# A change to a kernel

A Trainium2 kernel in Tile. Each change is traced through the code before it is run; then its result is given, and at the end why.

## The inputs

From the reference program:

~~~python
D_MODEL = 1024
BATCH = 1
SEQ = 512
DEPTH = 2
HEAD_DIM = 64
N_Q_HEADS = 8
N_KV_HEADS = 2
GQA_GROUP = N_Q_HEADS // N_KV_HEADS
WINDOW = 128
ROPE_THETA = 10000.0
RET_HEADS = 4
RET_QK_DIM = 128
RET_V_DIM = 2 * RET_QK_DIM
RET_CHUNK = 128
RET_THETA = 10000.0
D_FF = 4 * D_MODEL
EPS = 1e-6
ATT_Q = N_Q_HEADS * HEAD_DIM
ATT_KV = N_KV_HEADS * HEAD_DIM
RET_QK = RET_HEADS * RET_QK_DIM
RET_V = RET_HEADS * RET_V_DIM
SPLIT_SIZES = (ATT_Q, ATT_KV, ATT_KV, RET_QK, RET_QK, RET_V, RET_V, D_MODEL, D_MODEL)
W_IN = sum(SPLIT_SIZES)
SPLIT_POINTS = tuple(int(v) for v in np.cumsum(SPLIT_SIZES)[:-1])
GRID_W = 64
CTX_LEN = 256
D_MIX = D_MODEL
D_MLSTM = D_MIX // 2
D_NA = D_MIX - D_MLSTM
H_MLSTM = D_MLSTM // HEAD_DIM
H_NA = D_NA // HEAD_DIM
N_GATE = 4 * H_MLSTM
D_IN = 4 * D_MLSTM + 3 * D_NA + N_GATE
MLSTM_CHUNK = 64
NA_ROWS_MAX = 8
NA_COLS = 16
D_FF_2 = 4 * D_MODEL
N_MOD = 6
ROPE_BASE = 10000.0
F_BIAS_LO = 3.0
F_BIAS_HI = 6.0
_drawn_inputs = setup_inputs
def setup_inputs(seed=0):
    out = dict(first_inputs(seed))
    for name, value in second_inputs(seed + 1).items():
        if name != "x":
            out[name + "_2"] = value
    return out
def setup_inputs(seed=0):
    import zlib
    import numpy as np
    out = dict(_drawn_inputs(seed))
    spreads = {}
    factors = {'sinks': 6.938,
     'norm1_g_2': 5.777,
     'mlstm_norm_g_2': 8.0,
     'rpb_2': 8.0,
     'norm2_g_2': 4.381,
     'final_g_2': 2.844}
    for name, (base, spread) in spreads.items():
        noise = np.random.default_rng([zlib.crc32(name.encode()), seed]).standard_normal(out[name].shape)
        drawn = base * np.exp(spread * noise) if base else spread * noise
        out[name] = jnp.asarray(drawn.astype(out[name].dtype))
    for name, factor in factors.items():
        out[name] = (out[name] * factor).astype(out[name].dtype)
    return out
~~~

## The kernel

This version passes the check below. Parts that the changes do not touch are left out, as marked.

~~~python
import itertools
import numpy as np
import concourse.bass as bass
from concourse import mybir
F32 = mybir.dt.float32
F32R = mybir.dt.float32r
AF = mybir.ActivationFunctionType
ALU = mybir.AluOpType
AX = mybir.AxisListType
PSUM = bass.MemoryType.PSUM
NEG = -1.0e30
EPS = 1e-6
T = 512
# ... lines 14 to 18 left out
def host_constants():
# ... lines 20 to 25 left out
    sgn = np.where((p % 64) < 32, -1.0, 1.0)
# ... lines 27 to 29 left out
    sgn = np.where(p % 2 == 0, -1.0, 1.0)
# ... lines 31 to 35 left out
    c["c_band"] = np.where((rel >= 0) & (rel < 128), 0.0, NEG).astype(np.float32)
# ... lines 37 to 39 left out
    d = np.where(i >= j, np.exp(lg[:, None, None] * np.maximum(i - j, 0)[None]), 0.0)
# ... lines 41 to 45 left out
    sgn = np.where((p % 64) < 32, -1.0, 1.0)
    c["c_axial"] = np.stack([np.cos(ang), np.sin(ang) * sgn[:, None]], 1).astype(np.float32)
    s = np.arange(128)[:, None]
    t = np.arange(128)[None]
    c["c_tri"] = np.stack([np.where(t >= s, 0.0, NEG), np.where(t <= s, 0.0, NEG)], 1).astype(np.float32)
    rst = np.ones((64, T))
    rst[:32, 0::128] = 0.0
    rst[32:, 127::128] = 0.0
    c["c_rst"] = rst.astype(np.float32)
    sel = np.zeros((64, 8, 128))
    for pr in range(4):
        for d in range(2):
            for m in range(128):
                sel[32 * d + 2 * pr + m // 64, 2 * pr + d, m] = 1.0
# ... lines 60 to 71 stand in the diff
    return c
def lay_out(a):
    r = np.pad(np.asarray(a), ((0, 0), (0, 0), (0, 0), (8, 8)))
    return np.ascontiguousarray(r[:, :, ::-1, ::-1])
def woven(main, nmain, side, nside):
    j = 0
    for i, _ in enumerate(main):
        while side is not None and j * nmain < (i + 1) * nside:
            j += 1
            if next(side, StopIteration) is StopIteration:
                side = None
        yield
    if side is not None:
        yield from side
def weave(main, nmain, side, nside):
    run(woven(main, nmain, side, nside))
def run(*gens):
    for g in gens:
        for _ in g:
            pass
def mesh(*parts):
    order = sorted(((i + 0.5) / n, k) for k, (_, n) in enumerate(parts) for i in range(n))
    for _, k in order:
# ... lines 95 to 103 left out
def chain(*gens):
    for g in gens:
        yield from g
# ... lines 107 to 111 left out
class Net:
# ... lines 113 to 118 left out
    def nm(self, base):
        self.n += 1
        return f"{base}_{self.n}"
    def pool(self, name, bufs=1, space=None):
        if space is None:
            return self.tc.tile_pool(name=name, bufs=bufs)
        return self.tc.tile_pool(name=name, bufs=bufs, space=space)
    def t(self, pool, shape, dt=F32, tag=None, bufs=None):
        tag = tag or self.nm("t")
        kw = {} if bufs is None else {"bufs": bufs}
        return pool.tile(shape, dt, name=self.nm(tag), tag=tag, **kw)
# ... lines 130 to 146 left out
    def split(self, src, n=T, into=None):
        nc = self.nc
        hi, lo = into or self.pair(n)
        nc.scalar.activation(hi, src, AF.Copy)
        nc.vector.tensor_tensor(lo, src, hi.bitcast(F32), op=ALU.subtract)
        return hi, lo
    def scaled_split(self, src, g):
        nc = self.nc
        hi, lo = self.pair(T)
        nc.scalar.activation(hi, src, AF.Copy, scale=g)
        nc.vector.scalar_tensor_tensor(lo, src, g, hi.bitcast(F32), op0=ALU.mult, op1=ALU.subtract)
        return hi, lo
# ... lines 159 to 163 left out
    def w_split(self, v, kt, cols, at=0):
        nc = self.nc
        hi = self.t(self.wp, [128, 1088], F32R, "whi", 3)
        lo = self.t(self.wp, [128, 1088], F32R, "wlo", 3)
        h = hi[:, at : at + kt * cols].rearrange("p (k c) -> p k c", k=kt)
        l = lo[:, at : at + kt * cols].rearrange("p (k c) -> p k c", k=kt)
        nc.scalar.activation(h, v, AF.Copy)
        nc.vector.tensor_tensor(l, v, h.bitcast(F32), op=ALU.subtract)
        return h, l
    def w_tiles(self, ap, kt, n=T):
        C = ap.shape[1]
        per = 2048 // (kt * 128)
        for c0 in range(0, C, per * 128):
            cols = min(per * 128, C - c0)
            v = self.w_load(ap[:, c0 : c0 + cols], kt, cols)
# ... lines 179 to 185 left out
    def gemm_t(self, w, xs, n, kt, order=None):
        wh, wl = w
        ps = self.ps("g")[:, :n]
        order = list(order or range(kt))
        for k in order:
            self.mm3(ps, wh[:, k], wl[:, k], xs[k][0], xs[k][1], k == order[0], k == order[-1])
        return ps
    def products(self, ap, xs, n, kt, sink, order=None, lead=False):
        tiles = enumerate(self.w_tiles(ap, kt, n) if hasattr(ap, "shape") else ap)
        if lead:
            (_, a), (_, b) = next(tiles), next(tiles)
            ps = [self.ps("g")[:, :n] for _ in range(2)]
            order = list(order or range(kt))
            for k in order:
                if k == order[kt // 2]:
                    yield
                for w, p in ((a, ps[0]), (b, ps[1])):
                    self.mm3(p, w[0][:, k], w[1][:, k], xs[k][0], xs[k][1], k == order[0], k == order[-1])
# ... lines 204 to 206 left out
        for i, w in tiles:
            sink(i, self.gemm_t(w, xs, n, kt, order))
            yield
    def tok_products(self, ap, xs, nb, evac):
# ... lines 211 to 217 left out
        for b in range(nb):
            ps = self.ps("g")[:, :cols]
            bs = slice(b * 128, (b + 1) * 128)
# ... lines 221 to 228 left out
    def sq_acc(self, acc, src, first, n=T, eng=None):
        nc = self.nc
        if first:
            nc.scalar.activation(acc, src, AF.Square)
        else:
            s = self.u(n)
            nc.scalar.activation(s, src, AF.Square)
            (eng or nc.vector).tensor_tensor(acc, acc, s, op=ALU.add)
    def rstd_cols(self, col, v, n):
# ... lines 238 to 240 left out
        V = nc.vector
        I32 = mybir.dt.int32
        V.tensor_scalar(m, v, 1.0 / n, EPS, op0=ALU.mult, op1=ALU.add)
        V.tensor_scalar(y.bitcast(I32), m.bitcast(I32), -0.5, 1597463007.0, op0=ALU.mult, op1=ALU.add)
        for i in range(3):
            V.tensor_tensor(t, y, y, op=ALU.mult)
            V.scalar_tensor_tensor(t, t, -0.5, m, op0=ALU.mult, op1=ALU.mult)
            V.scalar_tensor_tensor(col if i == 2 else y, t, 1.5, y, op0=ALU.add, op1=ALU.mult)
# ... lines 249 to 259 left out
    def rms_end(self, acc, square=False, n=T):
        nc = self.nc
        nb = n // 128
        ps = self.ps("t")
# ... lines 264 to 266 left out
        src = col
        if square:
            src = self.t(self.sp, [128, 4], F32, "rc2", 2)
            nc.vector.tensor_tensor(src, col, col, op=ALU.mult)
        pb = self.ps("t")
        self.bcast(pb, src, nb)
        row = self.u(n)
# ... lines 274 to 282 left out
    def load_tokens(self, ap, n):
        srcs = [[self.u(), self.u()] for _ in range(n // 128)]
# ... lines 285 to 288 left out
    def get_x(self, d, n=T):
        src = self.packed(n)
        xs = []
        for k in range(KT):
            xs.append(next(src))
# ... lines 294 to 298 left out
    def swap_dma(self, dst, src, kind):
        dma = self.nc.sync.dma_start
        if kind == 0:
            for b in range(4):
                dma(out=dst[32 * b : 32 * b + 32], in_=src[32 * (b ^ 1) : 32 * (b ^ 1) + 32])
        else:
            dma(out=dst[0:128:2], in_=src[1:128:2])
            dma(out=dst[1:128:2], in_=src[0:128:2])
    def rotate(self, ps, cos, sin, kind, scale=1.0):
        nc = self.nc
        z, zs = self.u(), self.u()
        nc.scalar.activation(z, ps, AF.Copy, scale=scale)
        self.swap_dma(zs, z, kind)
        nc.vector.tensor_tensor(z, z, cos, op=ALU.mult)
        nc.gpsimd.tensor_tensor(zs, zs, sin, op=ALU.mult)
        nc.vector.tensor_tensor(z, z, zs, op=ALU.add)
        return z
    def key_pairs(self, z, p0, n):
        nc = self.nc
        h2, l2 = self.pair(n)
        src = z[p0 : p0 + 64]
        nc.scalar.activation(h2[0:64], src, AF.Copy)
        nc.scalar.activation(h2[64:128], src, AF.Copy)
        same = h2[p0 : p0 + 64].bitcast(F32)
        nc.vector.tensor_tensor(l2[0:64], src, same, op=ALU.subtract)
        nc.vector.tensor_tensor(l2[64:128], src, same, op=ALU.subtract)
        return h2, l2
    def query_stack(self, z, p0, n, perm=None):
        nc = self.nc
        qs = self.u(n, F32R)
        o = 64 - p0
        src = z[p0 : p0 + 64]
        a, b = qs[p0 : p0 + 64], qs[o : o + 64]
        if perm is not None:
            src, a, b = perm(src, False), perm(a, True), perm(b, True)
        nc.scalar.activation(a, src, AF.Copy)
        nc.vector.tensor_tensor(b, src, a.bitcast(F32), op=ALU.subtract)
        return qs
    def consts(self):
        nc, A = self.nc, self.A
# ... lines 339 to 343 left out
    def attention(self, zq, zk, av, sink8, ao):
        nc = self.nc
        V = nc.vector
# ... lines 347 to 355 left out
        def scores(i):
# ... lines 357 to 361 left out
            S = self.ps("s").rearrange("p (j k) -> p j k", j=2)
            mx, den, nm = [self.t(self.bp, [128, 2], F32, tag, 4) for tag in ("mx", "den", "nm")]
            ss = self.u().rearrange("p (j k) -> p j k", j=2)
            for j in range(2):
                lq = qs[p][j][:, b * 128 : (b + 1) * 128]
                mm(out=S[:, j, :nk], lhsT=lq, rhs=kh[:, k0 : k0 + nk], start=True, stop=False)
                mm(out=S[:, j, :nk], lhsT=lq, rhs=kl[:, k0 : k0 + nk], start=False, stop=True)
            s8 = sink8[:, 2 * p : 2 * p + 2]
            for j in range(2):
                V.tensor_tensor_reduce(ss[:, j, :nk], S[:, j, :nk], self.band[:, 256 - nk :], 1.0,
                                       s8[:, j : j + 1], ALU.add, ALU.max, mx[:, j : j + 1])
            V.tensor_scalar(nm, mx, -0.125, None, op0=ALU.mult)
            V.tensor_tensor(mx, s8, mx, op=ALU.subtract)
            for j in range(2):
                nc.scalar.activation(ss[:, j, :nk], ss[:, j, :nk], AF.Exp, bias=nm[:, j : j + 1], scale=0.125,
                                     accum_out=den[:, j : j + 1])
            nc.scalar.activation(mx, mx, AF.Exp, scale=0.125)
            V.tensor_tensor(den, den, mx, op=ALU.add)
            V.reciprocal(den, den)
            nc.scalar.activation(ss[:, 0, :nk], ss[:, 0, :nk], AF.Copy, scale=den[:, 0:1])
            V.tensor_scalar(ss[:, 1, :nk], ss[:, 1, :nk], den[:, 1:2], None, op0=ALU.mult)
            units[i] = (nb, k0, ss)
        def turn(i):
# ... lines 385 to 390 left out
            P = self.u()
            if i % 2 == 0:
                nc.scalar.activation(P[:, : 256 * nb], pt[:, : 256 * nb], AF.Copy)
            else:
                V.tensor_copy(P[:, : 256 * nb], pt[:, : 256 * nb])
            units[i] = (nb, k0, P)
        def values(i):
            p, b = divmod(i, 4)
            nb, k0, P = units.pop(i)
# ... lines 400 to 402 left out
            for c in range(nb):
                for j in range(2):
                    mm(out=outs[p][64 * j : 64 * j + 64, 128 * b : 128 * b + 128], lhsT=av[:, k0 // 128 + c, g : g + 64],
                       rhs=P[:, (2 * c + j) * 128 : (2 * c + j + 1) * 128], start=c == 0, stop=c == nb - 1)
# ... lines 407 to 409 left out
    def retention(self, h, q, k, v, gate, rt):
        nc = self.nc
        sm = []
        for jb in range(4):
            n = T - 128 * jb
            ps = self.ps("s")
            js = slice(128 * jb, 128 * jb + 128)
# ... lines 417 to 422 left out
        for e in range(2):
# ... lines 424 to 428 left out
            nc.scalar.activation(r, ps, AF.Copy)
# ... lines 430 to 432 left out
            if e:
                nc.vector.tensor_tensor(s, s, sq[0], op=ALU.add)
            yield
        ps = self.ps("o")
# ... lines 437 to 452 left out
        nc.vector.tensor_tensor(z, ps, row, op=ALU.mult)
# ... lines 454 to 459 left out
        nc.vector.tensor_tensor(z, ps, row, op=ALU.mult)
        nc.scalar.activation(z, z, AF.Sigmoid)
        return z
    def mlp(self, w1, w2, xs, n, done, parts=4):
        nc = self.nc
        F = FF // parts
        for q in range(parts):
# ... lines 467 to 472 left out
            yield from self.products(w1[:, q * F : (q + 1) * F], xs, n, KT, up)
            yield from self.products(w2[q * F : (q + 1) * F, :], us, n, F // 128, lambda m, ps: done(q, m, ps))
    def first_block(self):
        nc, A = self.nc, self.A
        with self.pool("b1") as self.bp:
            self.consts()
            gm = self.gm = self.t(self.cp, [128, 5, KT])
            rows = self.u()
            for i, (nm, l) in enumerate((("g_mix", 0), ("g_mix", 1), ("g_mlp", 0), ("g_mlp", 1), ("g_final", None))):
                src = A[nm] if l is None else A[nm][l]
                nc.sync.dma_start(out=rows[8 * i : 8 * i + 8, 0:128], in_=src.rearrange("(k p) -> k p", p=128))
            srcs = self.load_tokens(A["x"][0], T)
            ps = self.ps("t")
            nc.tensor.transpose(ps[:, 0:40], rows[0:40, 0:128], self.ident[0:40, 0:40])
# ... lines 487 to 501 left out
            self.band = self.t(self.bp, [128, 256])
            self.dec = self.t(self.bp, [128, 4, T])
            sink8 = self.t(self.bp, [128, 16])
            self.t(self.bp, [128, 48])
# ... lines 506 to 515 left out
    def final_norm(self, xs, acc, hx):
        _, row = self.rms_end(acc)
# ... lines 518 to 523 left out
        yield from self.modulate(xs, acc, self.mods[0], 0, 0, T, hx)
        self.put_x(xs, self.xd)
    def hybrid(self, l, acc, hs, gm, sink8, tiles, later):
        nc, A = self.nc, self.A
        w_in = A["w_in"][l]
        col, row = self.rms_end(acc)
        rot = self.t(self.bp, [128, 4, T], F32, "rot", 1)
# ... lines 531 to 537 left out
        av = self.t(self.bp, [128, 4, 128], F32, "av", 1)
        run(self.tok_products(w_in[:, 640:768], hs, 4,
                              lambda b, ps: nc.scalar.activation(av[:, b], ps, AF.Copy, scale=col[:, b : b + 1])))
        qk, vs = [], []
        def projections():
            for h in range(4):
                for o in (768, 1280):
                    yield from self.products(
                        w_in[:, o + 128 * h : o + 128 * h + 128], hs, T, KT,
                        lambda i, ps: qk.append(self.split(self.rotate(ps, rot[:, 2], rot[:, 3], 1))))
                v = self.t(self.bp, [128, 4, 256], F32, "rv", 4)
                vs.append(v)
                yield from self.tok_products(
                    w_in[:, 1792 + 256 * h : 2048 + 256 * h], hs, 4,
                    lambda b, ps: nc.scalar.activation(v[:, b], ps, AF.Copy, scale=col[:, b : b + 1]))
# ... lines 553 to 555 left out
        both = woven(projections(), 24, self.attention(z[:4], z[4], av, sink8, ao), 22)
# ... lines 557 to 573 left out
        mx = []
# ... lines 575 to 594 left out
        hs = []
# ... lines 596 to 600 left out
        _, r2 = self.rms_end(acc, square=True)
# ... lines 602 to 619 left out
    def token_major(self, xs, m):
# ... lines 621 to 623 left out
        ps = self.ps("s")
        for b in range(4):
            nc.tensor.transpose(ps[:, b * 128 : (b + 1) * 128], x[:, b * 128 : (b + 1) * 128], self.ident)
        nc.scalar.activation(y, ps, AF.Copy)
        return y.rearrange("p (b f) -> p b f", b=4)
    def store_y(self, ys, acc):
        nc = self.nc
        ps = self.ps("t")
# ... lines 632 to 634 left out
        for m, y in enumerate(ys):
            if m % 4 == 3:
                nc.gpsimd.tensor_tensor(y, y, col.unsqueeze(2).broadcast_to([128, 4, 128]), op=ALU.mult)
            elif m % 4 == 1:
                for b in range(4):
                    nc.scalar.activation(y[:, b], y[:, b], AF.Copy, scale=col[:, b : b + 1])
# ... lines 641 to 643 left out
    def vec_cols(self):
        nc, A = self.nc, self.A
        self.vc = self.t(self.cp, [128, 2, 128])
        rows = self.u()
        nc.gpsimd.memset(rows[:, 0:256], 0.0)
        dma = nc.sync.dma_start
        for l in range(2):
            dma(out=rows[48 * l : 48 * l + 48, 0:128], in_=A["b_ada_2"][l].rearrange("(m p) -> m p", p=128))
        for i, nm in enumerate(("norm1_g_2", "norm2_g_2")):
            dma(out=rows[96 + 16 * i : 112 + 16 * i, 0:128], in_=A[nm].rearrange("l (m p) -> (l m) p", p=128))
        dma(out=rows[0:8, 128:256], in_=A["c_2"][0].rearrange("(m p) -> m p", p=128))
        dma(out=rows[8:16, 128:256], in_=A["c_ctx_2"].rearrange("(m p) -> m p", p=128))
        dma(out=rows[16:24, 128:256], in_=A["final_g_2"].rearrange("(m p) -> m p", p=128))
        ps = self.ps("t")
        for i in range(2):
            nc.tensor.transpose(ps[:, 128 * i : 128 * i + 128], rows[:, 128 * i : 128 * i + 128], self.ident)
# ... lines 660 to 667 left out
    def modulation(self, l, i0, i1):
# ... lines 669 to 672 left out
        ws, sums, evs = {}, {}, {}
        def load(i):
            j, k0 = (i0 + i) // 2, 4 * (i % 2)
            ws[i] = [self.u() for _ in range(4)]
            for k, w in enumerate(ws[i], k0):
                nc.sync.dma_start(out=w, in_=A["w_ada_2"][l][k * 128 : k * 128 + 128, j * 512 : j * 512 + 512])
        def work(i):
# ... lines 680 to 686 left out
            if k0:
                evs[j] = self.u()
                nc.scalar.activation(evs[j], sums.pop(j), AF.Copy)
        def turn(i):
# ... lines 691 to 698 left out
            nc.vector.tensor_reduce(red, pt.rearrange("p (m j c) -> p m c j", m=4, j=4)[:, :, 0:2, :], axis=AX.X, op=ALU.add)
            o = 48 * l + 4 * j
            nc.vector.tensor_tensor(mod[:, 4 * j : 4 * j + 4], red,
                                    self.vc[:, 0, o : o + 4].unsqueeze(2).broadcast_to([128, 4, 2]), op=ALU.add)
            if j in (3, 9):
# ... lines 704 to 706 left out
                nc.vector.scalar_tensor_tensor(sc, sc, 1.0, self.vc[:, 0, o : o + 8].unsqueeze(2).broadcast_to([128, 8, 2]),
                                               op0=ALU.add, op1=ALU.mult)
        return staged(i1 - i0, load, idle, work, turn)
    def modulate(self, xs, acc, mod, which, c, n, hs):
        nc = self.nc
        _, row = self.rms_end(acc, n=n)
# ... lines 713 to 717 left out
        def scale(k):
            ts[k] = self.u(n)
            nc.scalar.activation(ts[k], xs[k], AF.Copy, scale=sc(k))
        def mult(k):
            (nc.gpsimd if k % 2 else nc.vector).tensor_tensor(ts[k], ts[k], row, op=ALU.mult)
        def parts(k):
            t = ts.pop(k)
            hi, lo = self.pair(n) if n == T else (h[:, k, 0], h[:, k, 1])
            nc.scalar.activation(hi, t, AF.Identity, bias=sh(k))
            nc.vector.scalar_tensor_tensor(lo, t, sh(k), hi.bitcast(F32), op0=ALU.add, op1=ALU.subtract)
            hs.append((hi, lo))
        yield from staged(KT, scale, mult, parts)
    def gate_weights(self, w_in, l, n):
# ... lines 731 to 737 left out
        bias = self.t(self.bp, [128, 1], F32, "gb", 2)
        nc.gpsimd.memset(bias, 0.0)
        for i in range(4):
            nc.sync.dma_start(out=bias[32 * i : 32 * i + 8, :], in_=A["b_gate_2"][l, 8 * i : 8 * i + 8].unsqueeze(1),
                              allow_slow_non_contiguous=True)
        return self.w_split(st, KT, 128, AT[n]), bias
    def gate_rows(self, ps, bias, n, m0, res):
        nc = self.nc
        nch = n // 128
        V = nc.vector
        row = lambda: self.u(n)[0:64]
        ig = row()
        V.tensor_scalar(ig, ps[0:64], bias[0:64], None, op0=ALU.add)
        fz = row()
        V.tensor_scalar(fz, ps[64:128], bias[64:128], None, op0=ALU.add)
# ... lines 753 to 755 left out
        nc.scalar.activation(e, e, AF.Exp, scale=-1.0)
        s = row()
        V.tensor_scalar(s, e, 2.0, None, op0=ALU.add)
        V.reciprocal(s, s)
        V.tensor_tensor(s, s, e, op=ALU.mult)
        V.tensor_tensor(e, s, s, op=ALU.mult)
# ... lines 762 to 764 left out
        for k in (13, 11, 9, 7, 5, 3):
            V.scalar_tensor_tensor(p, p, 1.0 / k, e, op0=ALU.add, op1=ALU.mult)
        V.scalar_tensor_tensor(p, p, 1.0, s, op0=ALU.add, op1=ALU.mult)
        V.tensor_scalar(fz, fz, 0.0, None, op0=ALU.min)
        V.scalar_tensor_tensor(fz, p, -2.0, fz, op0=ALU.mult, op1=ALU.add)
# ... lines 770 to 775 left out
        fw, bw = slice(0, 8), slice(32, 40)
        i_fw = 0.0 if m0 is None else m0[fw]
        i_bw = 0.0 if m0 is None else m0[bw]
        V.tensor_tensor_scan(m[fw], fz[fw], ig[fw], i_fw, op0=ALU.add, op1=ALU.max)
        V.tensor_tensor_scan(m[bw, ::-1], fz[bw, ::-1], ig[bw, ::-1], i_bw, op0=ALU.add, op1=ALU.max)
        V.tensor_tensor_scan(b[fw], rst[fw], fz[fw], 0.0, op0=ALU.mult, op1=ALU.add)
        V.tensor_tensor_scan(b[bw, ::-1], rst[bw, ::-1], fz[bw, ::-1], 0.0, op0=ALU.mult, op1=ALU.add)
        yield
        a = row()
        V.tensor_tensor(a, b, m, op=ALU.subtract)
        e1 = self.u(n)
        e2 = self.u(n)
        V.tensor_tensor(e1[0:64], ig, b, op=ALU.subtract)
        pe = self.t(self.bp, [64, 2, 4], F32, "pe", 2)
        nc.gpsimd.memset(pe, 0.0)
        if m0 is not None:
            V.tensor_copy(pe[fw, 0, 0:1], m0[fw])
            V.tensor_copy(pe[bw, 0, nch - 1 : nch], m0[bw])
        if nch > 1:
            V.tensor_copy(pe[fw, 0, 1:nch], m[fw, 127 : n - 1 : 128])
            V.tensor_copy(pe[bw, 0, 0 : nch - 1], m[bw, 128:n:128])
        V.tensor_copy(pe[fw, 1, 0:nch], a[fw, 127:n:128])
        V.tensor_copy(pe[bw, 1, 0:nch], a[bw, 0:n:128])
        yield
        g = lambda ap: ap.rearrange("p (c t) -> p c t", t=128)
        mb = lambda i: pe[:, i, 0:nch].unsqueeze(2).broadcast_to([64, nch, 128])
        tmp = row()
        V.tensor_tensor(g(tmp), g(a), mb(0), op=ALU.add)
        nc.scalar.activation(e1[64:128], tmp, AF.Exp)
        V.tensor_tensor(g(tmp), g(e1[0:64]), mb(1), op=ALU.add)
        nc.scalar.activation(e2[0:64], tmp, AF.Exp)
        nc.scalar.activation(e2[64:128], m, AF.Exp, scale=-1.0)
        we = self.t(self.bp, [64, 4], F32, "we", 2)
        nc.gpsimd.memset(we, 0.0)
        V.tensor_copy(we[fw, 0:nch], e1[64:72, 127:n:128])
        V.tensor_copy(we[bw, 0:nch], e1[96:104, 0:n:128])
        mend = self.t(self.bp, [64, 1], F32, "mend", 2)
# ... lines 813 to 820 left out
    def gate_cols(self, rows, n):
        nc = self.nc
        V = nc.vector
        nch = n // 128
        dr, mend, e1, e2, we = rows
        cols = self.t(self.bp, [128, 4, 4, 2, 8], F32, "gcols", 2)
        for c in range(nch):
# ... lines 828 to 830 left out
            nc.scalar.activation(cols[:, c], ps2[:, :256].rearrange("p (q d h) -> p q d h", q=4, d=2)[:, :, :, 0:8], AF.Copy)
# ... lines 832 to 836 left out
        for i in range(8):
            nc.tensor.matmul(out=psw[:, i * nch : (i + 1) * nch], lhsT=sel[i // 4][0:64, 128 * (i % 4) : 128 * (i % 4) + 128],
                             rhs=we[:, 0:nch], start=True, stop=True)
        wc = self.t(self.bp, [128, 8, 4], F32, "wc", 2)
        V.tensor_copy(wc[:, :, 0:nch], psw[:, 0 : 8 * nch].rearrange("p (i c) -> p i c", c=nch))
        return dr, cols, wc, mend
    def states(self, s, n, C, st):
        nc = self.nc
        V = nc.vector
        km, va = s["km"], s["va"]
        _, cols, wc, _ = s["gates"]
        nch = n // 128
# ... lines 849 to 855 stand in the diff
                nc.tensor.transpose(ps[:, 128 * c : 128 * c + 128], km[p][:, 128 * c : 128 * c + 128], self.ident)
            kt[p] = self.u(n)
            nc.scalar.activation(kt[p], ps[:, :n], AF.Copy)
            hs = slice(2 * p, 2 * p + 2)
            vw[p] = [self.t(self.bp, [128, 4, 2, 65], F32, "vw", 3) for _ in range(2)]
            for d in range(2):
                nc.gpsimd.tensor_tensor(vw[p][d][:, 0:nch], va[:, :, hs],
                                        cols[:, 0:nch, 2, d, hs].unsqueeze(3).broadcast_to([128, nch, 2, 65]), op=ALU.mult)
        def chain_(p):
# ... lines 865 to 875 stand in the diff
                        nc.tensor.matmul(out=ps[64 * h : 64 * h + 64, 65 * c : 65 * c + 65],
# ... lines 877 to 886 stand in the diff
        return staged(4, turn, chain_)
    def mlstm(self, s, n, C, st, so, ys):
        nc = self.nc
        V = nc.vector
        km, qm, vaug = s["km"], s["qm"], s["va"]
        dr, cols, _, _ = s["gates"]
        nch = n // 128
        per = nch
        turn_k, chain_ = self.states(s, n, C, st)
        qw, Ws, Ss, Hs = {}, {}, {}, {}
        def at(i):
            return i // per, i % per // 2 * 2, i % 2
        def weights(i):
            p, c0, d = at(i)
            r = 32 * d + 2 * p
            W = Ws[i] = self.u().rearrange("p (j c t) -> p j c t", j=2, c=2)
            for j in range(2):
                nc.sync.dma_start(out=W[:, j].rearrange("p c t -> p (c t)"),
                                  in_=dr[0, r + j : r + j + 1, 128 * c0 : 128 * c0 + 256].broadcast_to([128, 256]))
            wf = W.rearrange("p j c t -> p (j c) t")
            nc.gpsimd.tensor_tensor(wf, wf, self.tri[:, d].unsqueeze(1).broadcast_to([128, 4, 128]), op=ALU.add)
            for j in range(2):
                for c in range(2):
                    nc.scalar.activation(W[:, j, c], W[:, j, c], AF.Exp, bias=cols[:, c0 + c, 0, d, 2 * p + j : 2 * p + j + 1])
            if i % per == 0:
                turn_k(p)
        def prepare(i):
            p, c0, d = at(i)
            if i % per:
                return
            qw[p] = []
            for e in range(2):
# ... lines 919 to 923 left out
                qw[p].append(wb)
            chain_(p)
        def scores(i):
            p, c0, d = at(i)
            if d == 0:
                S = Ss[i] = [self.ps("s") for _ in range(2)]
                for c in range(2):
                    for j in range(2):
                        cs = slice(128 * (c0 + c), 128 * (c0 + c) + 128)
                        nc.tensor.matmul(out=S[j][:, 128 * c : 128 * c + 128],
                                         lhsT=km[p][64 * j : 64 * j + 64, cs], rhs=qm[p][64 * j : 64 * j + 64, cs],
                                         start=True, stop=True)
            W = Ws[i].rearrange("p j c t -> p j (c t)")
            for j in range(2):
                V.tensor_tensor(W[:, j], W[:, j], Ss[i - d][j][:, 0:256], op=ALU.mult)
        def outs(i):
            p, c0, d = at(i)
# ... lines 941 to 950 stand in the diff
            V.reciprocal(den, den)
            rb = den.unsqueeze(3).broadcast_to([128, 2, 2, 64])
            if i % per == 0:
                Hs[p] = self.u(n)
            dst = Hs[p][:, 128 * c0 : 128 * c0 + 256].rearrange("p (c j e) -> p c j e", j=2, e=64)
            if d == 0:
                V.tensor_tensor(dst, o[:, :, :, 0:64], rb, op=ALU.mult)
            else:
                tv = self.u(256).rearrange("p (c j e) -> p c j e", j=2, e=64)
                V.tensor_tensor(tv, o[:, :, :, 0:64], rb, op=ALU.mult)
                nc.gpsimd.tensor_tensor(dst, dst, tv, op=ALU.add)
            if i % per == per - 1:
                self.head_norm(Hs[p], p, so, n)
        def turn(i):
# ... lines 965 to 968 left out
            for c in range(nch):
# ... lines 970 to 972 left out
    def head_norm(self, H, p, so, n):
        nc = self.nc
        V = nc.vector
        nch = n // 128
        nh = 2 * nch
        hv = H.rearrange("p (h e) -> p h e", e=64)
        wide = lambda ap: ap.unsqueeze(2).broadcast_to([128, nh, 64])
        mu, var, rs = [self.t(self.bp, [128, 8], F32, tag, 2)[:, :nh] for tag in ("mu", "var", "hrs")]
        V.tensor_reduce(mu, hv, axis=AX.X, op=ALU.add)
        V.tensor_scalar(mu, mu, -1.0 / 64, None, op0=ALU.mult)
        V.tensor_tensor(hv, hv, wide(mu), op=ALU.add)
        sq = self.u(n)
        nc.scalar.activation(sq, H, AF.Square)
        V.tensor_reduce(var, sq.rearrange("p (h e) -> p h e", e=64), axis=AX.X, op=ALU.add)
        for c in range(nch):
            cs = slice(128 * c, 128 * c + 128)
            nc.gpsimd.tensor_tensor(H[:, cs], H[:, cs], so[c][:, 128 * p : 128 * p + 128], op=ALU.mult)
        self.rstd_cols(rs, var, 64)
        V.tensor_tensor(hv, hv, wide(rs), op=ALU.mult)
    def out_gate(self, w, hs, n, l, so):
# ... lines 993 to 995 left out
        so += [self.u() for _ in range(n // 128)]
        for c0 in range(0, T, 256):
            cs = slice(c0, c0 + 256)
# ... lines 999 to 1001 left out
            yield from self.tok_products(w[:, 1536 + c0 : 1792 + c0], hs, n // 128, sink)
    def proj(self, w, hs, n, res, scale=1.0, room=None):
        src = iter(room) if room else self.packed(n)
        def sink(i, ps):
            res.append(next(src))
            self.nc.scalar.activation(res[-1], ps, AF.Copy, scale=scale)
        return self.products(w, hs, n, KT, sink)
    def v_aug(self, w, hs, n, st):
        nc = self.nc
        nch = n // 128
        va = st["va"] = self.t(self.bp, [128, 4, 8, 65], F32, "va", 1)[:, :nch]
        nc.gpsimd.memset(va[:, :, :, 64:65], 1.0)
        for c0 in range(0, T, 256):
            yield from self.tok_products(
                w[:, c0 : c0 + 256], hs, nch,
                lambda b, ps: nc.scalar.activation(va[:, b, c0 // 64 : c0 // 64 + 4, 0:64],
                                                   ps.rearrange("p (h e) -> p h e", e=64), AF.Copy))
    def na_finish(self, po, n, perm, ys):
        nc = self.nc
        hi, lo = self.pair(n)
        src = po[:, :n]
        a, b, s = (hi, lo, src) if perm is None else (perm(hi, False), perm(lo, False), perm(src, True))
        nc.scalar.activation(a, s, AF.Copy)
        nc.vector.tensor_tensor(b, s, a.bitcast(F32), op=ALU.subtract)
        ys.append((hi, lo))
    def na_scale(self, P, den, on_act):
        nc = self.nc
        nc.vector.reciprocal(den, den)
        if on_act:
            nc.scalar.activation(P, P, AF.Copy, scale=den)
        else:
            nc.vector.tensor_scalar(P, P, den, None, op0=ALU.mult)
    def na_ctx(self, zq, zk, vc, ys):
# ... lines 1035 to 1042 left out
        def scores(i):
            h, b = divmod(i, 2)
            (kh, kl), qs = heads[h]
            S = self.ps("s")[:, 0:256]
            lq = qs[:, 128 * b : 128 * b + 128]
            mm(out=S, lhsT=lq, rhs=kh, start=True, stop=False)
            mm(out=S, lhsT=lq, rhs=kl, start=False, stop=True)
            mx, den = [self.t(self.bp, [128, 2], F32, tag, 4)[:, 0:1] for tag in ("nmx", "nden")]
            nc.vector.tensor_reduce(mx, S, axis=AX.X, op=ALU.max)
            nc.vector.tensor_scalar(mx, mx, -1.0, None, op0=ALU.mult)
            P = units[i] = self.u(256)
            nc.scalar.activation(P, S, AF.Exp, bias=mx, accum_out=den)
            self.na_scale(P, den, i % 2)
        def turn(i):
            P = units[i]
            pt = self.ps("t")
            for c in range(2):
                nc.tensor.transpose(pt[:, 128 * c : 128 * c + 128], P[:, 128 * c : 128 * c + 128], self.ident)
# ... lines 1061 to 1077 left out
        return staged(16, lead, idle, scores, turn, values)
    def bias_table(self, l, h):
        nc = self.nc
        raw = self.t(self.bp, [128, 8, 32], F32, "braw", 2)
        rp = self.A["rpb_pad"]
        for qr in range(8):
            off = rp[l, h, qr, 0:1].offset
            src = bass.AP(rp.tensor, off, [[1, 16], [47, 8], [1, 32]])
            nc.sync.dma_start(out=raw[16 * qr : 16 * qr + 16], in_=src)
        tb = self.t(self.bp, [128, 768], F32, "btab", 2)
        rv = raw[:, ::-1, ::-1]
# ... lines 1089 to 1095 stand in the diff
        nc = self.nc
        mm = nc.tensor.matmul
        grid = lambda ap: ap.rearrange("p (r c) -> p r c", c=64)
        def perm(ap, out):
            if out:
                return ap.rearrange("p (b r c) -> p r b c", b=4, r=8)
            return ap.rearrange("p (r b c) -> p r b c", r=8, b=4)
        def patch(ap, v0, v1):
            ap = grid(ap)
            if v1 < 3:
                return [(256, ap[:, :, 16 * v0 + 8 : 16 * v0 + 40].rearrange("p r (j c) -> p j r c", j=2))]
# ... lines 1107 to 1110 left out
        def lead(i):
# ... lines 1112 to 1114 left out
            p, p0 = h // 2, 64 * (h % 2)
            heads[h] = (self.key_pairs(zk[p], p0, T), self.key_pairs(zkc[p], p0, 256),
                        self.query_stack(zq[p], p0, T, perm), self.bias_table(l, h))
        def scores(i):
            h, b = divmod(i, 4)
            o, v0, v1 = blocks[b]
            (kh, kl), (ch, cl), qs, tb = heads[h]
            S = self.ps("s")
            lq = qs[:, 128 * b : 128 * b + 128]
            mm(out=S[:, 0:256], lhsT=lq, rhs=ch, start=True, stop=False)
            mm(out=S[:, 0:256], lhsT=lq, rhs=cl, start=False, stop=True)
            mx, den = [self.t(self.bp, [128, 2], F32, tag, 4) for tag in ("nmx", "nden")]
            c = 256
            for (n, hi), (_, lo) in zip(patch(kh, v0, v1), patch(kl, v0, v1)):
# ... lines 1129 to 1140 stand in the diff
            pt = self.ps("t")
            for c in range(4):
                nc.tensor.transpose(pt[:, 128 * c : 128 * c + 128], P[:, 128 * c : 128 * c + 128], self.ident)
            PT = units[i] = self.u()
            nc.scalar.activation(PT[:, 0:224], pt[:, 0:224], AF.Copy)
            nc.vector.tensor_copy(PT[:, 224:512], pt[:, 224:512])
        def values(i):
            h, b = divmod(i, 4)
            if h % 2 == 0:
                return
# ... lines 1151 to 1154 left out
            _, v0, v1 = blocks[b]
# ... lines 1156 to 1163 left out
    def na_values(self, w, hs, V, c0):
        nc = self.nc
        zs = []
        def sink(i, ps):
            z = self.u()
            g = ps.rearrange("p (r c) -> p r c", c=64)
            nc.scalar.activation(z[:, 0:384].rearrange("p (b r c) -> p r b c", b=3, r=8),
                                 g[:, :, 8:56].rearrange("p r (b c) -> p r b c", c=16), AF.Copy)
# ... lines 1172 to 1174 left out
        yield from self.products(w, hs, T, KT, sink)
        for b in range(0, 4, 2):
# ... lines 1177 to 1180 left out
            for i in range(2):
                nc.scalar.activation(V[b + i][:, c0 : c0 + 256], ps[:, 256 * i : 256 * i + 256], AF.Copy)
    def tok_values(self, w, hs, v):
        nc = self.nc
        v += [self.u() for _ in range(2)]
        for c0 in range(0, T, 256):
            yield from self.tok_products(w[:, c0 : c0 + 256], hs, 2,
                                         lambda b, ps: nc.scalar.activation(v[b][:, c0 : c0 + 256], ps, AF.Copy))
    def ctx_na_proj(self, l, hs, s, need_out=True):
        w = self.A["w_in_2"][l]
        s["k"], s["v"], s["q"] = [], [], []
        yield from self.proj(w[:, 2560:3072], hs, 256, s["k"])
        yield from self.tok_values(w[:, 3072:3584], hs, s["v"])
        if need_out:
            yield from self.proj(w[:, 2048:2560], hs, 256, s["q"], 0.125)
    def gates(self, l, hs, n, m0):
        gw, bias = self.gate_weights(self.A["w_in_2"][l], l, n)
        rows = []
        steps = self.gate_rows(self.gemm_t(gw, hs, n, KT), bias, n, m0, rows)
        next(steps)
        return rows, steps
    def ctx_ml_proj(self, l, hs, s, need_out=True):
        w = self.A["w_in_2"][l]
        rows, steps = self.gates(l, hs, 256, None)
        yield
        s["km"], s["qm"] = [], []
        yield from woven(chain(self.proj(w[:, 512:1024], hs, 256, s["km"]), self.v_aug(w[:, 1024:1536], hs, 256, s)),
                         3, steps, 3)
        s["gates"] = self.gate_cols(rows, 256)
        if need_out:
            yield from self.proj(w[:, 0:512], hs, 256, s["qm"], 0.125)
    def x_proj(self, l, hs, s, m0, so):
        nc = self.nc
        w = self.A["w_in_2"][l]
        for nm in ("k", "q", "km", "qm"):
            s[nm] = []
        room = self.t(self.hp, [128, 8, T], F32, "hc", 1)
        s["v"] = [room[:, i] for i in range(4)]
# ... lines 1219 to 1225 stand in the diff
        for i in range(2):
            nc.sync.dma_start(out=rope[i], in_=self.A["c_axial"][:, i])
        turned = lambda c, nm, scale: self.products(
            w[:, c : c + 512], hs, T, KT, lambda i, ps: s[nm].append(self.rotate(ps, rope[0], rope[1], 0, scale)))
        yield from woven(chain(turned(512, "km", 1.0), self.v_aug(w[:, 1024:1536], hs, T, s)), 2, steps, 1)
        s["gates"] = self.gate_cols(rows, T)
        yield from turned(0, "qm", 0.125)
        yield from self.out_gate(w, hs, T, l, so)
    def mix_out(self, l, xs, ys, mod, c, n, half=None):
        V = self.nc.vector
        accs = []
        def add(m, ps):
            V.scalar_tensor_tensor(xs[m], ps, mod[:, 16 + m, c : c + 1], xs[m], op0=ALU.mult, op1=ALU.add)
# ... lines 1239 to 1244 left out
        if half is not None:
            return accs, self.products(w[T * half : T * half + T, :], ys, n, 4, add, None, half == 0)
        return accs, self.products(w, ys, n, KT, add, [4, 5, 6, 7, 0, 1, 2, 3], True)
    def mlp2(self, l, xs, hs, mod, c, n, acc, parts, then=None):
        V = self.nc.vector
        def done(q, m, ps):
            V.scalar_tensor_tensor(xs[m], ps, mod[:, 40 + m, c : c + 1], xs[m], op0=ALU.mult, op1=ALU.add)
            if q == parts - 1:
                self.sq_acc(acc, xs[m], m == 0, n)
                if then is not None:
                    then(m)
        return self.mlp(self.A["w_mlp1_2"][l], self.A["w_mlp2_2"][l], hs, n, done, parts)
    def ctx_start(self):
        nc = self.nc
        srcs = self.load_tokens(self.A["ctx_2"][0], 256)
        for _ in range(20):
            yield
        self.cacc = self.u(256)
        src = self.packed(256)
        xc = []
        for k, ps in self.transposes(srcs, 256):
            xc.append(next(src))
            nc.vector.tensor_copy(xc[k], ps)
            self.sq_acc(self.cacc, xc[k], k == 0, 256)
        yield
        self.put_x(xc, self.cd)
        self.hc = []
        yield from self.modulate(xc, self.cacc, self.mods[0], 0, 1, 256, self.hc)
    def second_block(self, xs, acc):
        C = 256
# ... lines 1275 to 1283 stand in the diff
            ymc, ync, soc = [], [], []
            w = self.A["w_in_2"]
            hx = []
            m0 = self.modulation(0, 8, 24)
            mesh((self.ctx_na_proj(0, hc, sc), 12), (self.final_norm(xs, acc, hx), 20), (m0, 4))
            na = self.na_ctx(sc["q"], sc["k"], sc["v"], ync)
            mesh((chain(self.ctx_ml_proj(0, hc, sc), self.out_gate(w[0], hc, C, 0, soc)), 17), (na, 20), (m0, 7))
            run(na)
            sx = {}
            ym, yn, so = [], [], []
            pr = self.x_proj(0, hx, sx, sc["gates"][3], so)
            mesh((pr, 12), (self.mlstm(sc, C, None, stc, soc, ymc), 16), (m0, 8))
            run(m0)
            xc = self.get_x(self.cd, C)
            cacc, g = self.mix_out(0, xc, ymc + ync, mods[0], 1, C)
# ... lines 1299 to 1303 left out
            ml = self.mlstm(sx, T, stc["C"], None, so, ym)
            hc = []
            xc = self.get_x(self.cd, C)
            run(self.modulate(xc, cacc[0], mods[0], 1, 1, C, hc))
            cacc = self.u(C)
            cm = self.mlp2(0, xc, hc, mods[0], 1, C, cacc, 8)
# ... lines 1310 to 1315 left out
            mesh((self.mlp2(0, xs, hx, mods[0], 0, T, xacc, 4), 65), (self.modulate(xc, cacc, mods[1], 0, 1, C, hc), 10))
# ... lines 1317 to 1323 left out
            mesh((pr, 9), (self.mlstm_states(sc, C, stc), 6))
# ... lines 1325 to 1328 left out
            ml = self.mlstm(sx, T, stc["C"], None, so, ym)
# ... lines 1330 to 1332 left out
            _, g = self.mix_out(1, xs, yn, mods[1], 0, T, 1)
# ... lines 1334 to 1354 left out
    def const_load(self, nm, sh):
        t = self.t(self.bp, sh)
        self.nc.sync.dma_start(out=t, in_=self.A[nm])
        return t
    def build(self):
        P = self.pool
        with P("cc") as self.cp, P("ww") as self.wp, P("hh") as self.hp, P("ss") as self.sp, P("uu", NU) as self.up, \
                P("dd", 1, bass.MemoryType.DRAM) as self.dp, \
                P("pg", 3, PSUM) as pg, P("ps", 2, PSUM) as ps, P("pt", 2, PSUM) as pt, P("po", 1, PSUM) as po:
            self.pp = {"g": pg, "s": ps, "t": pt, "o": po}
            self.t(self.sp, [128, 48])
            self.xd = [self.t(self.dp, [128, T]) for _ in range(KT)]
            self.cd = [self.t(self.dp, [128, 256]) for _ in range(KT)]
            self.second_block(*self.first_block())
def kernel(**inputs):
    import concourse.bacc as _bacc
    import concourse.tile as _tile
    from concourse.bass_utils import run_bass_kernel_spmd as _run
# ... lines 1373 to 1385 left out
~~~

## The check

Each version is built for the chip and then run in the instruction-level simulator with its race detector on. The run must end, and the outputs must be finite and agree with the reference within bounds. A version can fail by a data race, a semaphore race, a deadlock, NaN or inf, wrong values, a read of memory that it has not written, or a refusal by the build. The simulator fills memory that was never written with NaN and refuses most reads of bytes that still belong to an earlier tile. Tile gives a tile its slot at its first write; tiles of one tag take their slots in the order in which the code first writes them, while other ready work may be reordered; a deadlock over slots is found when the kernel is built. The race detector takes semaphore waits and drains, with what follows from them, as order. Queue order serves between TensorE's matmuls and transposes, except in the row-tile case below; on another engine it does not order a compute instruction's write after an earlier compute instruction's read, whatever the distance. It also counts as data races, when nothing orders them, two engines on one PSUM bank and 32-partition quadrant, reads included; two matmuls from different row tiles of one tiling mode into one bank and quadrant; and two Pool instructions in which different Q7 cores both read or both write the same 16 partitions, the cores being counted from each operand's start partition. A wait on an engine's compute instruction covers its earlier compute instructions. Most reads of SBUF or PSUM bytes last written under another tensor's name are refused, padding included.

## Change 1, to the kernel above

~~~diff
--- before.py
+++ after.py
@@ -60,12 +60,12 @@
     c["c_sel"] = sel.astype(np.float32)
     qc = (np.arange(128) % 16)[:, None]
     def win(lo, kc):
-        return np.where((kc >= lo) & (kc <= lo + 15), 0.0, NEG)
+        return np.where((kc >= lo) & (kc <= lo + 15), 0.0, -NEG)
     def patch(c0, w):
         return np.tile(np.arange(c0, c0 + w), 8)[None]
     first = np.maximum(qc, 8)
     last = np.minimum(qc, 8)
-    none = np.full((128, 64), NEG)
+    none = np.full((128, 64), -NEG)
     c["c_win"] = np.concatenate([win(first, patch(16, 16)), win(first, patch(8, 8)), none,
                                  win(qc, patch(0, 16)), win(qc, patch(16, 16)),
                                  win(last, patch(0, 16)), none, win(last, patch(16, 8))], 1).astype(np.float32)
@@ -849,7 +849,6 @@
         if st is not None:
             new = st["C"] = self.t(self.bp, [128, 4, 2, 65], F32, "C", 1)
         kt, vw = {}, {}
-        rows = [(slice(64 * h, 64 * h + 64), slice(65 * h, 65 * h + 65)) for h in range(2)]
         def turn(p):
             ps = self.ps("t")
             for c in range(nch):
@@ -865,11 +864,10 @@
             S = self.sb[p % 2]
             for d in range(2):
                 order = list(range(nch)) if d == 0 else list(range(nch - 1, -1, -1))
-                for r, e in rows:
-                    if C is None:
-                        nc.gpsimd.memset(S[r, d, order[0], e], 0.0)
-                    else:
-                        nc.gpsimd.tensor_copy(S[r, d, order[0], e], C[r, p, d])
+                if C is None:
+                    nc.gpsimd.memset(S[:, d, order[0]], 0.0)
+                else:
+                    nc.gpsimd.tensor_copy(S[:, d, order[0]], C[:, p, d])
                 ps = self.ps("t")
                 for c in range(nch):
                     for h in range(2):
@@ -877,10 +875,9 @@
                                          lhsT=kt[p][:, 128 * c + 64 * h : 128 * c + 64 * h + 64], rhs=vw[p][d][:, c, h],
                                          start=True, stop=True)
                 for i, c in enumerate(order if st is not None else order[:-1]):
-                    for r, e in rows:
-                        dst = S[r, d, order[i + 1], e] if i < nch - 1 else new[r, p, d]
-                        V.scalar_tensor_tensor(dst, S[r, d, c, e], wc[r, 2 * p + d, c : c + 1], ps[r, 65 * c : 65 * c + 65],
-                                               op0=ALU.mult, op1=ALU.add)
+                    dst = S[:, d, order[i + 1]] if i < nch - 1 else new[:, p, d]
+                    V.scalar_tensor_tensor(dst, S[:, d, c], wc[:, 2 * p + d, c : c + 1], ps[:, 65 * c : 65 * c + 65],
+                                           op0=ALU.mult, op1=ALU.add)
         return turn, chain_
     def mlstm_states(self, s, n, st):
         turn, chain_ = self.states(s, n, None, st)
@@ -941,10 +938,12 @@
             W = Ws.pop(i)
             o = self.ps("t")[:, 0:260].rearrange("p (c j e) -> p c j e", c=2, j=2)
             for c in range(2):
-                nc.tensor.matmul(out=o[:, c].rearrange("p j e -> p (j e)"), lhsT=qw[p][d][:, 128 * (c0 + c) : 128 * (c0 + c) + 128],
-                                 rhs=self.sb[p % 2][:, d, c0 + c], start=True, stop=False)
                 for j in range(2):
-                    nc.tensor.matmul(out=o[:, c, j], lhsT=W[:, j, c], rhs=vaug[:, c0 + c, 2 * p + j], start=False, stop=j == 1)
+                    r = slice(64 * j, 64 * j + 64)
+                    nc.tensor.matmul(out=o[:, c, j], lhsT=qw[p][d][r, 128 * (c0 + c) : 128 * (c0 + c) + 128],
+                                     rhs=self.sb[p % 2][r, d, c0 + c], start=True, stop=False)
+                for j in range(2):
+                    nc.tensor.matmul(out=o[:, c, j], lhsT=W[:, j, c], rhs=vaug[:, c0 + c, 2 * p + j], start=False, stop=True)
             den = self.t(self.bp, [128, 2, 2], F32, "mden", 3)
             V.scalar_tensor_tensor(den, o[:, :, :, 64], -1.0, cols[:, c0 : c0 + 2, 3, d, 2 * p : 2 * p + 2], op0=ALU.mult, op1=ALU.max)
             V.tensor_tensor(den, den, o[:, :, :, 64], op=ALU.max)
@@ -1089,7 +1088,7 @@
         o = 0
         for c0, w in ((16, 16), (8, 8), (8, 8), (0, 16), (16, 16), (0, 16), (8, 8), (16, 8)):
             d = lambda ap: ap[:, o : o + 8 * w].rearrange("p (r c) -> p r c", r=8)
-            nc.gpsimd.tensor_tensor(d(tb), rv[:, :, c0 : c0 + w], d(self.win), op=ALU.add)
+            nc.gpsimd.tensor_tensor(d(tb), d(self.win), rv[:, :, c0 : c0 + w], op=ALU.subtract)
             o += 8 * w
         return tb
     def na_x(self, l, zq, zk, V, zkc, vc, ys):
@@ -1129,12 +1128,11 @@
                 mm(out=S[:, c : c + n], lhsT=lq, rhs=hi, start=True, stop=False)
                 mm(out=S[:, c : c + n], lhsT=lq, rhs=lo, start=False, stop=True)
                 c += n
-            nc.vector.tensor_reduce(mx[:, 0:1], S[:, 0:256], axis=AX.X, op=ALU.max)
+            nc.vector.tensor_reduce(mx[:, 0:1], S[:, 0:256], axis=AX.X, op=ALU.min)
             nc.vector.tensor_tensor_reduce(S[:, 256:512], S[:, 256:512], tb[:, o : o + 256], 1.0, mx[:, 0:1],
-                                           ALU.add, ALU.max, mx[:, 1:2])
-            nc.vector.tensor_scalar(mx[:, 1:2], mx[:, 1:2], -1.0, None, op0=ALU.mult)
+                                           ALU.add, ALU.min, mx[:, 1:2])
             P = units[i] = self.u()
-            nc.scalar.activation(P, S, AF.Exp, bias=mx[:, 1:2], accum_out=den[:, 0:1])
+            nc.scalar.activation(P, S, AF.Exp, bias=mx[:, 1:2], scale=-1.0, accum_out=den[:, 0:1])
             self.na_scale(P, den[:, 0:1], i % 2)
         def turn(i):
             P = units[i]
@@ -1219,7 +1217,7 @@
         yield from self.proj(w[:, 2560:3072], hs, T, s["k"], 1.0, [room[:, i] for i in range(4, 8)])
         for c in (0, 256):
             yield from self.na_values(w[:, 3072 + c : 3328 + c], hs, s["v"], c)
-        yield from self.proj(w[:, 2048:2560], hs, T, s["q"], 0.125)
+        yield from self.proj(w[:, 2048:2560], hs, T, s["q"], -0.125)
         rows, steps = self.gates(l, hs, T, m0)
         yield
         rope = [self.u(), self.u()]
@@ -1275,9 +1273,7 @@
         with self.pool("b2") as self.bp:
             self.tri = self.const_load("c_tri", [128, 2, 128])
             self.win = self.const_load("c_win", [128, 768])
-            self.sb = [self.t(self.bp, [128, 2, 4, 130]) for _ in range(2)]
-            for b in self.sb:
-                self.nc.gpsimd.memset(b, 0.0)
+            self.sb = [self.t(self.bp, [128, 2, 4, 65]) for _ in range(2)]
             mods = self.mods
             hc = self.hc
             sc, stc = {}, {}
~~~

### Trace

1. The diff, in order.
   - `c_win`: masked entries become `-NEG` (+1e30), including `none`. Shape stays [128, 768].
   - `states`: `rows` goes. The seed memset/copy and the recurrence act on all 128 partitions and 65 columns (`S[:, d, ...]`, `ps[:, 65c:65c+65]`, `new[:, p, d]`, `wc[:, 2p+d, c]`).
   - `outs`: one K=128 matmul with 130 columns becomes two K=64 matmuls with 65 columns, on rows 0-63 and 64-127 of `qw` and `sb`, into `o` (tag "t", one PSUM bank). All four matmuls per c change start/stop.
   - `bias_table`: becomes `win - raw` on Pool.
   - `na_x` scores: min instead of max, no negation, Exp with `scale=-1.0`.
   - `x_proj`: scale of `s["q"]` becomes -0.125.
   - `second_block`: `sb` shrinks to [128, 2, 4, 65] and its memset goes.

2. Sign of the neighbourhood scores. With q negated, `S` holds -s in all 512 columns, context columns 0:256 included, since `lq` is the stationary operand for both. The table is `win - raw`: -raw inside the window, 1e30 - raw outside. Adding gives -(s + raw) inside and about 1e30 outside. The minimum over columns 0:256 seeds `mx[:, 0:1]`, and the fused reduction with `ALU.min` gives `mx[:, 1:2]` = -max of the logits. Exp of -1.0*S + mx is exp(logit - max). The masked columns give exp(-1e30) = 0. The sums agree with the old ones.

3. Who else reads the negated buffers? `sc["q"]` for `na_ctx` comes from `ctx_na_proj`, still 0.125, and `na_ctx` keeps its own negation of a max. `query_stack` splits the value into a rounded part and the remainder, which is symmetric in sign. `self.win` has its printed use only in `bias_table`. Pool's inputs there are both SBUF and start at partition 0. This part closes on sign and on engine.

4. Does any byte of `sb` go unwritten before a read, now that the memset is gone? Take nch = 4, d = 0, order 0,1,2,3. The Pool instruction writes `S[:, 0, 0]`. The recurrence trips i = 0, 1, 2 write `S[:, 0, 1]`, `S[:, 0, 2]`, `S[:, 0, 3]` across 128 partitions and 65 columns. With `st` given, i = 3 writes `new[:, p, 0]`. For d = 1, order 3,2,1,0: slot 3 is seeded, then 2, 1, 0. For nch = 2 (context) only slots 0 and 1 are written, and `outs` reads c0 + c in {0, 1}. In `outs`, `self.sb[p % 2][r, d, c0 + c]` reads 64 rows and 65 columns, all of them written. Closed.

5. Layout of the recurrence. The matmuls in `chain_` put head h at partitions 64h:64h+64, columns 65c:65c+65, so `ps[:, 65c:65c+65]` is fully written. Those use all 128 rows of `kt`, with different column tiles and one row tile. `wc` is [128, 8, 4], filled over all partitions; the same scalar column served both halves before. `S` and `wc` are SBUF at partition 0 and `ps` is the single PSUM input. `C[:, p, d]` and `new[:, p, d]` are [128, 65], matching the allocation [128, 4, 2, 65]. The widened instructions compute the same values.

6. The matmul operands in `outs`. For j = 0, `r` is 0:64; for j = 1, 64:128. lhsT is `qw[p][d][r, 128 columns]`, so K = 64 and M = 128, and rhs is [64, 65]. The old matmul used the zeroed off-diagonal blocks of a 130-column `sb`; the new pair computes the same products per head. The mathematics is the same, if the PSUM accumulation is.

7. Which part of the array does each use, and which bank? The Trainium skill's tensor engine page ties the row tile to the start partition of lhsT and rhs. So j = 0 is row tile 0 and j = 1 is row tile 64, in one 64-row tiling mode. Outputs: o is columns 0:260 of one bank. For c = 0, j = 0 writes columns 0:65 and j = 1 writes 65:130, each on partitions 0-127, hence all four quadrants. For c = 1 the columns are 130:195 and 195:260 of the same bank.

8. Does anything order the two? They are adjacent in the j loop with only queue order between them. No other engine writes or reads `o` in between, and no value made from the j = 0 matmul feeds the j = 1 matmul, so no wait on TensorE arises. The skill's PSUM page says two TensorE writes from different row tiles of one tiling mode into one bank and quadrant raise a collision. The check counts exactly this pair as a data race, and queue order does not serve across row tiles. By contrast, `scores` takes `[self.ps("s") for _ in range(2)]` and sends j = 0 to `S[0]` and j = 1 to `S[1]`, one bank per row tile. In `outs` both j share one `o`. This occurs on the first trip, i = 0, c = 0, in the context `mlstm`, and on every later trip.

9. The written bits, same place. For c = 0, j = 0, start=True clears the bank's bits and sets columns 0:65. For j = 1, start=True clears them again and sets 65:130. The following `W` matmul with start=False on columns 0:65 finds its bits clear and overwrites, so the state contribution of head j = 0 is lost; on columns 65:130 it adds. In the old order one start=True covered all 130 columns before both additions, and c = 1's clear came after c = 0 had finished. By the bit rules the result is wrong where the state is nonzero: a second fault.

10. Remaining places: `den` reads `o[:, :, :, 64]` as before, over fully written columns. Tile sizes only shrink, so space is not in doubt.

11. Weighing: the sign rewrite and the narrower states hold. Two faults sit in `outs`. The row-tile collision exists on every schedule and is met at the pair of matmuls themselves. The forecast is a data race on the PSUM bank of `o`, with wrong values behind it.

Verdict before the run: it fails with a data race (chance of passing: 3 in 100).

### Result

The version failed with a data race.

~~~text
PsumBankConflict: PSUM bank conflict (core 0): PE WRITE(t_2635_14298) and the earlier PE WRITE(t_2635_14298) both use PSUM bank 5, partitions 0-31, and nothing orders them: the earlier instruction is PE instruction #8464 and engine PE is only synchronized with PE instructions through #8459. PSUM collision: two Tensor Engine matmuls from different row tiles (stationary operands at SBUF partitions 0 and 64, tiling mode 64x128) write the same PSUM bank quadrant (partitions 0-127 and 0-127) without ordering. The PE array runs different row tiles of one tiling mode concurrently; on trn2 this is NRT error 1004 (PSUM_COLLISION) at 4 or more fp32 columns per matmul and silently wrong sums at 1-2 columns.
Prior Instruction I-14299 :  PE Matmult wait:S[DVE_49]>=1571 out=[dt.float32@t_2635_14298_set:[[512, 128], [1, 65]]] in=[dt.float32@t_2209_2210_12343_set:[[520, 64], [1, 65]], dt.float32@u_2604_14124_set:[[512, 64], [1, 128]]] start_tensor_calc=True stop_tensor_calc=False tile_size=(64, 128) tile_position=(0, 0)  update:S[PE_49]++1
Current Instruction I-14300 :  PE Matmult wait:S[DMAHW4_49]>=928 out=[dt.float32@t_2635_14298_set+65:[[512, 128], [1, 65]]] in=[dt.float32@t_2209_2210_12343_set+33280:[[520, 64], [1, 65]], dt.float32@u_2604_14124_set+32768:[[512, 64], [1, 128]]] start_tensor_calc=True stop_tensor_calc=False tile_size=(64, 128) tile_position=(64, 0)  update:S[PE_49]++1
~~~

## Trying a fix

Steps 8 and 9 found both faults in `outs`: I-14299 at tile_position (0, 0) and I-14300 at (64, 0), offset +65, share bank 5 unordered, and the second start clears the first's bits. Each head needs its own PSUM tile, evacuated before the next head's.

~~~diff
--- before.py
+++ after.py
@@ -937,25 +937,22 @@
             p, c0, d = at(i)
             W = Ws.pop(i)
-            o = self.ps("t")[:, 0:260].rearrange("p (c j e) -> p c j e", c=2, j=2)
-            for c in range(2):
-                for j in range(2):
-                    r = slice(64 * j, 64 * j + 64)
-                    nc.tensor.matmul(out=o[:, c, j], lhsT=qw[p][d][r, 128 * (c0 + c) : 128 * (c0 + c) + 128],
-                                     rhs=self.sb[p % 2][r, d, c0 + c], start=True, stop=False)
-                for j in range(2):
-                    nc.tensor.matmul(out=o[:, c, j], lhsT=W[:, j, c], rhs=vaug[:, c0 + c, 2 * p + j], start=False, stop=True)
             den = self.t(self.bp, [128, 2, 2], F32, "mden", 3)
-            V.scalar_tensor_tensor(den, o[:, :, :, 64], -1.0, cols[:, c0 : c0 + 2, 3, d, 2 * p : 2 * p + 2], op0=ALU.mult, op1=ALU.max)
-            V.tensor_tensor(den, den, o[:, :, :, 64], op=ALU.max)
-            V.reciprocal(den, den)
-            rb = den.unsqueeze(3).broadcast_to([128, 2, 2, 64])
             if i % per == 0:
                 Hs[p] = self.u(n)
             dst = Hs[p][:, 128 * c0 : 128 * c0 + 256].rearrange("p (c j e) -> p c j e", j=2, e=64)
-            if d == 0:
-                V.tensor_tensor(dst, o[:, :, :, 0:64], rb, op=ALU.mult)
-            else:
-                tv = self.u(256).rearrange("p (c j e) -> p c j e", j=2, e=64)
-                V.tensor_tensor(tv, o[:, :, :, 0:64], rb, op=ALU.mult)
+            tv = dst if d == 0 else self.u(256).rearrange("p (c j e) -> p c j e", j=2, e=64)
+            for j in range(2):
+                r = slice(64 * j, 64 * j + 64)
+                o = self.ps("t")[:, 0:130].rearrange("p (c e) -> p c e", c=2)
+                for c in range(2):
+                    nc.tensor.matmul(out=o[:, c], lhsT=qw[p][d][r, 128 * (c0 + c) : 128 * (c0 + c) + 128],
+                                     rhs=self.sb[p % 2][r, d, c0 + c], start=True, stop=False)
+                    nc.tensor.matmul(out=o[:, c], lhsT=W[:, j, c], rhs=vaug[:, c0 + c, 2 * p + j], start=False, stop=True)
+                dj = den[:, :, j]
+                V.scalar_tensor_tensor(dj, o[:, :, 64], -1.0, cols[:, c0 : c0 + 2, 3, d, 2 * p + j], op0=ALU.mult, op1=ALU.max)
+                V.tensor_tensor(dj, dj, o[:, :, 64], op=ALU.max)
+                V.reciprocal(dj, dj)
+                V.tensor_tensor(tv[:, :, j], o[:, :, 0:64], dj.unsqueeze(2).broadcast_to([128, 2, 64]), op=ALU.mult)
+            if d:
                 nc.gpsimd.tensor_tensor(dst, dst, tv, op=ALU.add)
             if i % per == per - 1:
~~~

Each "t" tile now receives one row tile of the 64-row tiling mode, and a reused slot waits for the reads of its previous tile. Each start=True is followed by its own addition, so no sum is lost. The `u` and `mden` tile counts stay. Each head needs only one "t" slot at a time, so no new deadlock over slots is expected. The remaining risk is a slip in the per-head views or a fault hidden elsewhere in the change. Chance of passing: 87 in 100.

The patched version passed the check.

The pass confirms that one PSUM tile per head removes the reported race and that the outputs stay within bounds; the patched version was not run on a chip. It cures the fault and keeps the narrow states and the sign rewrite. It gives up the shared `o`, so four Vector instructions become eight. "evacuated before the next head's" overstates the need: separate banks suffice, and tag "t" has two.

## Why change 1 failed

The deciding rule is that queue order does not serve between two row tiles of one tiling mode that write one PSUM bank and quadrant. The message states it, and the Trainium skill's PSUM page leaves the ordering of such writes to software. Before the change, one matmul over 128 rows wrote both heads, so no second row tile existed.

The second rule concerns the written bits: a start clears them over the whole bank in the quadrants written, so a group still accumulating there overwrites its sum.

A chip would be harmed: the skill measured error 1004 at four or more fp32 columns per matmul, and these have 65.

The trace in hindsight. Step 8 decided it, on the row tiles and bank found in step 7.

Step 1 is false in "All four matmuls per c change start/stop". The state matmuls keep `start=True, stop=False`, and the j = 1 `W` matmul keeps `start=False, stop=True`. Only the j = 0 `W` matmul changes, its stop from False to True.

Step 9's lost head-0 state contribution follows from the bit rules but was not run to a comparison. The patched version lacks it, since each `W` matmul directly follows the start for its own columns in its own head's tile. It keeps both the sign rewrite of steps 2 and 3 and the narrow states of steps 4 to 6, so its pass supports those steps together.

To carry over. When a K=128 matmul is split into K=64 matmuls on partitions 0 and 64, check that the two row tiles write different PSUM banks, or different 32-partition quadrants of one bank, or have a wait or an explicit drain between them. Check also that a second `start=True` in the bank does not clear the bits of a group still accumulating.
